# A change to a kernel

A Trainium2 kernel in Tile. Each change is traced through the code before it is run; then its result is given, and at the end why.

## The inputs

From the reference program:

~~~python
D_MODEL = 1024
BATCH = 1
SEQ = 512
DEPTH = 1
CHUNK = 64
N_PREV_CHUNKS = 8
BAND = (N_PREV_CHUNKS + 1) * CHUNK
HEAD_DIM = 64
H_A = 8
H_B = 4
V_DIM_B = 2 * HEAD_DIM
W_A = H_A * HEAD_DIM
QK_B = H_B * 2 * HEAD_DIM
W_B = H_B * V_DIM_B
REL_CLIP = 128
N_REL = 2 * REL_CLIP + 1
ROT_DIM = HEAD_DIM // 4
ROPE_THETA = 500000.0
D_FF = 4 * D_MODEL
Q_BLOCK = 128
LN_EPS = 1e-5
RMS_EPS = 1e-5
NEG_INF = -1e30
DEEPNORM_ALPHA = (2.0 * DEPTH) ** 0.25
DEEPNORM_BETA = (8.0 * DEPTH) ** -0.25
N_GATES = 2
IN_COLS = 3 * W_A + 2 * QK_B + W_B + N_GATES * D_MODEL
GDN_HEADS = 4
GDN_HEAD_DIM = 128
GDN_WIDTH = GDN_HEADS * GDN_HEAD_DIM
GDN_CONV = 4
GDN_CHUNK = 64
DIL_HEADS = 8
DIL_HEAD_DIM = 64
DIL_WIDTH = DIL_HEADS * DIL_HEAD_DIM
DIL_PATTERNS = ((128, 1), (512, 4), (2048, 16))
BAND_BLOCK = 128
MIX_WIDTH = GDN_WIDTH + DIL_WIDTH
IN_COLS_2 = 3 * GDN_WIDTH + GDN_WIDTH + 2 * GDN_HEADS + 3 * DIL_WIDTH
D_FF_2 = 2816
FFN_CONV = 3
EPS = 1e-6
_drawn_inputs = setup_inputs
def setup_inputs(seed=0):
    out = dict(first_inputs(seed))
    for name, value in second_inputs(seed + 1).items():
        if name != "x":
            out[name + "_2"] = value
    return out
def setup_inputs(seed=0):
    import zlib
    import numpy as np
    out = dict(_drawn_inputs(seed))
    spreads = {}
    factors = {'b_gate': 5.35,
     'rel_bias': 2.824,
     'lambda_q1': 64.0,
     'lambda_q2': 3.346,
     'lambda_k2': 5.142,
     'subln_g': 3.553,
     'norm1_w_2': 3.73,
     'gdn_norm_w_2': 6.157,
     'norm2_w_2': 10.81,
     'final_norm_w_2': 8.017}
    for name, (base, spread) in spreads.items():
        noise = np.random.default_rng([zlib.crc32(name.encode()), seed]).standard_normal(out[name].shape)
        drawn = base * np.exp(spread * noise) if base else spread * noise
        out[name] = __import__('jax').numpy.asarray(drawn.astype(out[name].dtype))
    for name, factor in factors.items():
        out[name] = (out[name] * factor).astype(out[name].dtype)
    return out
~~~

## The kernel

This version passes the check below. Parts that the changes do not touch are left out, as marked.

~~~python
import math
from contextlib import ExitStack
import numpy as np
import concourse.bass as bass
import concourse.tile as tile
from concourse import mybir
F32 = mybir.dt.float32
F32R = mybir.dt.float32r
I32 = mybir.dt.int32
AF = mybir.ActivationFunctionType
ALU = mybir.AluOpType
AX = mybir.AxisListType
PSUM = bass.MemoryType.PSUM
P = 128
S = 512
D = 1024
ALPHA = 2.0 ** 0.25
BIG = 1.0e30
C_BG = 0
C_SUB = C_BG + 16
C_ROT = C_SUB + 1
C_CQ = C_ROT + 4
C_CF = C_CQ + 12 * 4
C_GN = C_CF + 44 * 3
N_COLS = C_GN + 1
N_MASKS = 2 * P + 2 + 64 + 2 * P
LIMIT = {"T": 4, "PT": 2, "ra": 3, "rb": 1, "sc": 2, "tr": 2, "pv": 1}
KN = {'ahead': 3, 'pu': 1.6, 'du': 1.4, 'tr': 1.8, 'gs': 1.0, 'gp': 1.3, 'so': 1.0, 'gf': 1.0, 'ch': 1.0, 'gg': 1.0, 'up': 1.0, 'cv': 1.0, 'ln': 1.0, 'gn': 1.0, 'ro': 1.6, 'a_gap': 6.4, 'd_gap': 5.5, 'l_gap': 4.6, 'p_gap': 4.5, 's_gap': 2.0, 'f_gap': 2.5, 'wlo': 1.2}
class Order:
    def __init__(self):
        self.clock, self.tasks, self.held, self.queues = 0.0, [], {}, {}
    def spawn(self, gen, wait=0.0):
        task = [self.clock + wait, gen]
        self.tasks.append(task)
        return task
    def defer(self, wait, fn):
        def one():
            fn()
            return
            yield
        return self.spawn(one(), wait)
    def step(self, task):
        try:
            task[0] = self.clock + next(task[1])
        except StopIteration:
            self.tasks.remove(task)
    def did(self):
        for task in list(self.tasks):
            if task in self.tasks and task[0] <= self.clock:
                self.step(task)
    def first(self):
        task = min(self.tasks, key=lambda x: x[0])
        self.clock = max(self.clock, task[0])
        if self.clock > 5000:
            raise RuntimeError(f"{self.held} {self.queues} " + str([g.gi_frame.f_locals.get("i") for _, g in self.tasks]) + str([(g.gi_code.co_name, g.gi_frame.f_lineno) for _, g in self.tasks]))
        self.step(task)
    def finish(self, tasks):
        while any(task in self.tasks for task in tasks):
            self.first()
    def ends(self, tasks):
        while any(task in self.tasks for task in tasks):
            yield 0.2
    def force(self, task):
        while task in self.tasks:
            self.step(task)
    def drain(self):
        while self.tasks:
            self.first()
    def lease(self, tag, n=1, urgent=False):
        queue, me = self.queues.setdefault(tag, []), object()
        queue.insert(0 if urgent else len(queue), me)
        while queue[0] is not me or self.held.get(tag, 0) + n > LIMIT[tag]:
            yield 0.1
        queue.pop(0)
        self.held[tag] = self.held.get(tag, 0) + n
    def grab(self, tag):
        while self.held.get(tag, 0) + 1 > LIMIT[tag]:
            self.first()
        self.held[tag] = self.held.get(tag, 0) + 1
    def free(self, tag, n=1):
        self.held[tag] -= n
class Halves:
    def __init__(self, tiles):
        self.tiles = tiles
    def __getitem__(self, key):
        p, k, t = key
        if isinstance(k, slice):
            return self.tiles[k.start // 4][p, k.start % 4:k.start % 4 + k.stop - k.start, t]
        return self.tiles[k // 4][p, k % 4, t]
class Weights:
    def __init__(self, tc, ctx, order, wts, raw_bufs=3, bufs=4, ahead=None):
        self.nc, self.order, self.wts, self.n = tc.nc, order, wts, wts.shape[0]
        self.raw_p = ctx.enter_context(tc.tile_pool(name="wraw", bufs=raw_bufs))
        self.hi_p = ctx.enter_context(tc.tile_pool(name="whi", bufs=bufs))
        self.lo_p = ctx.enter_context(tc.tile_pool(name="wlo", bufs=bufs))
        self.loaded = self.made = self.used = 0
        self.raw, self.parts, self.tasks = {}, {}, {}
        self.raw_bufs, self.ahead = raw_bufs, int(KN["ahead"])
    def load(self, upto):
        while self.loaded < min(upto, self.n):
            c = self.loaded
            t = self.raw_p.tile([P, 1024], F32, tag="raw", name=f"raw{c}")
            self.nc.sync.dma_start(out=t, in_=self.wts[c])
            self.raw[c] = t
            self.loaded += 1
    def make(self, upto):
        while self.made < min(upto, self.n):
            c = self.made
            self.made += 1
            self.load(c + 1)
            hi = self.hi_p.tile([P, 1024], F32R, tag="hi", name=f"whi{c}")
            lo = self.lo_p.tile([P, 1024], F32R, tag="lo", name=f"wlo{c}")
            self.parts[c] = (hi, lo)
            self.nc.scalar.copy(hi, self.raw[c])
            self.tasks[c] = self.order.defer(KN["wlo"], lambda c=c, hi=hi, lo=lo: self.rest(c, hi, lo))
    def rest(self, c, hi, lo):
        self.nc.vector.tensor_tensor(lo, self.raw.pop(c), hi.bitcast(F32), ALU.subtract)
        self.load(c + 1 + self.raw_bufs)
    def take(self, n):
        c = self.used
        self.make(c + (n if n > 1 else 1 + self.ahead))
        for i in range(n):
            self.order.force(self.tasks.pop(c + i))
        self.used += n
        return [self.parts.pop(c + i) for i in range(n)]
def build(tc, A):
    with ExitStack() as ctx:
        with tc.manual_schedule():
            body(tc, ctx, A)
def body(tc, ctx, A):
    nc = tc.nc
    out = A["out"]
    order = Order()
    spawn, defer, did, finish, drain = order.spawn, order.defer, order.did, order.finish, order.drain
    lease, grab, free = order.lease, order.grab, order.free
    W = Weights(tc, ctx, order, A["wts"])
    const = ctx.enter_context(tc.tile_pool(name="const", bufs=1))
    big = ctx.enter_context(tc.tile_pool(name="big", bufs=1))
    att = ctx.enter_context(tc.tile_pool(name="att", bufs=2))
    sm = ctx.enter_context(tc.tile_pool(name="sm", bufs=4))
    ps = ctx.enter_context(tc.tile_pool(name="ps", bufs=1, space=PSUM))
    dram = ctx.enter_context(tc.tile_pool(name="dr", bufs=1, space=bass.MemoryType.DRAM))
    tt, stt, ts_ = nc.vector.tensor_tensor, nc.vector.scalar_tensor_tensor, nc.vector.tensor_scalar
    act = nc.scalar.activation
    uid = [0]
    def nm(s):
        uid[0] += 1
        return f"{s}_{uid[0]}"
    def slot(tag, shape=(P, S), dt=F32):
        return big.tile(list(shape), dt, tag=tag, name=nm(tag))
    def tmp(tag, shape=(P, S), dt=F32):
        return att.tile(list(shape), dt, tag=tag, bufs=LIMIT[tag], name=nm(tag))
    def mm():
        return ps.tile([P, S], F32, tag="mm", bufs=3, name=nm("mm"))
    def bank(tag):
        return ps.tile([P, S], F32, tag=tag, bufs=LIMIT[tag], name=nm(tag))
    def small(tag, n=1, dt=F32, bufs=4):
        return sm.tile([P, n], dt, tag=tag, bufs=bufs, name=nm(tag))
    def mmul(o, l, r, start, stop):
        n = 1
        for d in r.shape[1:]:
            n *= d
        order.clock += max(n, 128) / 2400.0 * (1 if l.dtype == F32R else 4)
        nc.tensor.matmul(o, l, r, start=start, stop=stop)
    def transposes(o, srcs):
        for j, s in enumerate(srcs):
            order.clock += 0.109
            nc.tensor.transpose(o[:, j * P:(j + 1) * P], s, ident)
    def mm3(o, l, r, first, last):
        (lh, ll), (rh, rl) = l, r
        mmul(o, lh, rh, first, False)
        mmul(o, lh, rl, False, False)
        mmul(o, ll, rh, False, last)
    def proj_f(n, X, evac, kt=8, halves=None):
        def cols_of(s, k):
            return slice((s * kt + k) * P, (s * kt + k + 1) * P)
        j = 0
        if halves:
            ws = W.take(4)
            os = [mm(), mm(), mm(), bank("pv")]
            for half in range(2):
                halves[half]()
                ts = slice(256 * half, 256 * half + 256)
                for i in range(4):
                    wh, wl = ws[i]
                    for k in range(8):
                        c = cols_of(0, k)
                        mm3(os[i][:, ts], (wh[:, c], wl[:, c]), (X[0][:, k, ts], X[1][:, k, ts]), k == 0, k == 7)
                        if k % 2:
                            did()
                    if half:
                        W.make(W.used + i + 1)
                        evac(i, os[i])
            j = 4
        while j < n:
            (wh, wl), = W.take(1)
            for s in range(8 // kt):
                o = mm()
                for k in range(kt):
                    c = cols_of(s, k)
                    mm3(o, (wh[:, c], wl[:, c]), (X[0][:, k, :], X[1][:, k, :]), k == 0, k == kt - 1)
                    did()
                evac(j, o)
                j += 1
    def proj_t(parts, X, evac):
        n = sum(len(ks) // 2 for _, ks in parts)
        ws = W.take(n)
        for t in range(4):
            ts = slice(t * P, (t + 1) * P)
            i = 0
            for g, ks in parts:
                o = mm()
                for k0 in ks[::2]:
                    wh, wl = ws[i]
                    i += 1
                    for kk in range(2):
                        k = k0 + kk
                        c = slice(kk * S, (kk + 1) * S)
                        mm3(o, (X[0](k)[:, ts], X[1](k)[:, ts]), (wh[:, c], wl[:, c]), k == ks[0], k == ks[-1])
                        did()
                    if t == 3:
                        W.make(W.used + i)
                evac(g, t, o)
    def whole(X):
        return [(lambda k, x=x: x[:, k, :]) for x in X]
    def split(hi, lo, src):
        nc.scalar.copy(hi, src)
        tt(lo, src, hi.bitcast(F32), ALU.subtract)
    def rsqrt(v, n):
        b = small(f"rb{n}", n, I32, 1)
        ts_(b, v.bitcast(I32), 1, None, ALU.logical_shift_right)
        y = small(f"ry{n}", n, I32, 1)
        ts_(y, b, -1.0, float(0x5F3759DF), ALU.mult, ALU.add)
        y = y.bitcast(F32)
        for _ in range(3):
            t = small(f"rt{n}", n, F32, 1)
            tt(t, y, y, ALU.mult)
            stt(t, t, -0.5, v, ALU.mult, ALU.mult)
            y2 = small(f"rz{n}", n, F32, 3)
            stt(y2, t, 1.5, y, ALU.add, ALU.mult)
            y = y2
        return y
    xr = [slot("H6", (P, 4, S)), slot("H7", (P, 4, S))]
    W.load(1)
    for k in range(8):
        nc.sync.dma_start(out=xr[k // 4][:, k % 4, :], in_=A["xT"][k])
    W.load(3)
    ident = const.tile([P, P], F32, name="ident")
    nc.sync.dma_start(out=ident, in_=A["ident"])
    cols = const.tile([P, N_COLS], F32, name="cols")
    nc.sync.dma_start(out=cols, in_=A["cols"])
    X = [slot("Xh", (P, 8, S), F32R), slot("Xl", (P, 8, S), F32R)]
    W.make(1)
    finish(list(order.tasks))
    for k in range(8):
        split(X[0][:, k, :], X[1][:, k, :], xr[k // 4][:, k % 4, :])
    posi = slot("E0", (P, S), I32)
    nc.sync.dma_start(out=posi, in_=A["positions"].to_broadcast([P, S]))
    rope2 = slot("E2", (P, 4, S))
    ropeC, ropeS, lams, lpr = (rope2[:, i, :] for i in range(4))
    for i, n in enumerate(("lambda_q1", "lambda_k1", "lambda_q2", "lambda_k2")):
        nc.sync.dma_start(out=lams[:, i * 64:(i + 1) * 64], in_=A[n].to_broadcast([P, 64]))
    hb = const.tile([P, 16], F32, name="hb")
    lamn = const.tile([P, 1], F32, name="lamn")
    sub8 = const.tile([P, 1], F32, name="sub8")
    def tables():
        ts_(hb, cols[:, C_BG:C_BG + 16], 0.5, None, ALU.mult)
        ts_(sub8, cols[:, C_SUB:C_SUB + 1], 0.8, None, ALU.mult)
        taps = cols[:, C_CQ:C_CQ + 48]
        ts_(taps, taps, 0.5, None, ALU.mult)
        an = slot("E1", (P, 2, S))
        ang, nr = an[:, 0, :], an[:, 1, :]
        inv, sgn, rot, nrot = (cols[:, C_ROT + i:C_ROT + i + 1] for i in range(4))
        nc.vector.tensor_copy(ang, posi)
        ts_(ang, ang, inv, None, ALU.mult)
        magic = 1.5 * 2.0 ** 23
        ts_(nr, ang, 1.0 / (2 * math.pi), magic, ALU.mult, ALU.add)
        ts_(nr, nr, magic, None, ALU.subtract)
        yield 3
        rest = 2 * math.pi
        for bits in (8, 10, 24):
            e = math.floor(math.log2(rest))
            c = math.floor(rest / 2.0 ** (e - bits + 1)) * 2.0 ** (e - bits + 1) if bits < 24 else float(np.float32(rest))
            rest -= c
            stt(ang, nr, -c, ang, ALU.mult, ALU.add)
        yield 3
        pi = float(np.nextafter(np.float32(math.pi), np.float32(0)))
        ts_(ang, ang, pi, -pi, ALU.min, ALU.max)
        stt(nr, ang, -1.0, ang, ALU.mult, ALU.max)
        ts_(nr, nr, -1.0, math.pi / 2, ALU.mult, ALU.add)
        yield 4
        act(ropeS, ang, AF.Sin)
        act(ropeC, nr, AF.Sin)
        yield 3
        ts_(ropeS, ropeS, sgn, None, ALU.mult)
        ts_(ropeC, ropeC, rot, nrot, ALU.mult, ALU.add)
        ls = small("ls", 2, bufs=1)
        pr = lpr[:, :64]
        for i in range(2):
            nc.vector.tensor_tensor_reduce(pr, lams[:, i * 128:i * 128 + 64], lams[:, i * 128 + 64:i * 128 + 128],
                                           1.0, 0.0, ALU.mult, ALU.add, accum_out=ls[:, i:i + 1])
        yield 3
        act(ls, ls, AF.Exp)
        yield 2
        tt(lamn, ls[:, 1:2], ls[:, 0:1], ALU.subtract)
        ts_(lamn, lamn, -(0.8 - 0.6 * math.exp(0.0)), None, ALU.add)
    def score_max(T, sc, strip, m):
        N = T.shape[1]
        nc.vector.tensor_tensor_reduce(T, sc[:, :N], strip[:, S - N:], -1.0, 3.0e38, ALU.add, ALU.min, accum_out=m)
    def head_pair(N):
        n = 1 if N <= 256 else 2
        def heads(get):
            ts = [get() for _ in range(n)]
            return [ts[0][:, :N], ts[1][:, :N] if n == 2 else ts[0][:, N:2 * N]]
        return n, heads
    def pair_unit(i, hp, q, k, v, strips, pv, dst, may):
        N = (i + 1) * P
        n, heads = head_pair(N)
        two = (slice(0, 64), slice(64, 128))
        sc = []
        yield from lease("sc", 2)
        for r in two:
            sc.append(bank("sc"))
            mmul(sc[-1][:, :N], q[r, hp, i * P:(i + 1) * P], k[r, hp, :N], True, True)
        yield from lease("T", n)
        yield KN["pu"] * (0.3)
        m, sums, rs = small("m", 2), small("sums", 2), small("rs", 2)
        T = heads(lambda: tmp("T"))
        for e in range(2):
            score_max(T[e], sc[e], strips(2 * hp + e), m[:, e:e + 1])
        free("sc", 2)
        yield KN["pu"] * (0.2 + N / 480.0)
        for e in range(2):
            act(T[e], T[e], AF.Exp, bias=m[:, e:e + 1], scale=-1.0, accum_out=sums[:, e:e + 1])
        yield KN["pu"] * (0.5 + N / 600.0)
        nc.vector.reciprocal(rs, sums)
        for e in range(2):
            ts_(T[e], T[e], rs[:, e:e + 1], None, ALU.mult)
        yield KN["pu"] * (0.6 + N / 960.0)
        yield from lease("tr", n)
        tr = heads(lambda: bank("tr"))
        for e in range(2):
            transposes(tr[e], [T[e][:, jt * P:(jt + 1) * P] for jt in range(i + 1)])
        free("T", n)
        yield from lease("PT", n)
        yield KN["pu"] * (0.2)
        PT = heads(lambda: tmp("PT"))
        nc.scalar.copy(PT[0], tr[0])
        nc.vector.tensor_copy(PT[1], tr[1])
        free("tr", n)
        yield KN["pu"] * (0.4 + N / 960.0)
        if i not in pv:
            pv[i] = None
            yield from lease("pv")
            pv[i] = [bank("pv"), 0]
        while pv[i] is None:
            yield 0.1
        o = pv[i][0]
        for jt in range(i + 1):
            for e, r in enumerate(two):
                c = slice((2 * hp + e) * 64, (2 * hp + e + 1) * 64)
                mmul(o[r, hp * P:(hp + 1) * P], v[:, jt, c], PT[e][:, jt * P:(jt + 1) * P], jt == 0, jt == i)
        free("PT", n)
        pv[i][1] += 1
        if pv[i][1] == 4:
            yield KN["pu"] * (0.2)
            while not may():
                yield 0.2
            ts = slice(i * P, (i + 1) * P)
            split(dst[0][:, :, ts], dst[1][:, :, ts], o.rearrange("p (j t) -> p j t", j=4))
            free("pv")
    def pair_attention(q, k, v, strips, dst, gap, may=lambda: True):
        pv, units = {}, []
        for i in range(4):
            for hp in range(4):
                units.append(spawn(pair_unit(i, hp, q, k, v, strips, pv, dst, may)))
                yield gap
        yield from order.ends(units)
    qa = slot("H0", (P, 4, S))
    ka = slot("H1", (P, 4, S))
    va = slot("H2", (P, 4, S))
    strips = slot("R", (P, 8, S))
    proj_f(4, X, lambda j, o: act(qa[:, j, :], o, AF.Copy, scale=0.125))
    for h in range(8):
        nc.sync.dma_start(out=strips[:, h, :], in_=A["rel"][h])
    nc.vector.memset(strips[0:64, :, 448:512], -BIG)
    tab = spawn(tables())
    proj_f(4, X, lambda j, o: nc.vector.tensor_copy(ka[:, j, :], o))
    proj_t([(0, range(8))], whole(X), lambda g, t, o: nc.scalar.copy(va[:, t, :], o))
    finish([tab])
    OA = [slot("E0", (P, 4, S), F32R), slot("E1", (P, 4, S), F32R)]
    attn_a = spawn(pair_attention(qa, ka, va, lambda h: strips[:, h, :], OA, KN["a_gap"]))
    qb = slot("H4", (P, 4, S))
    kb = slot("H5", (P, 4, S))
    vb = slot("H6", (P, 4, S))
    perm = list(range(8, 16)) + list(range(8)) + list(range(16, 32))
    def rope(dst, scale):
# ... lines 398 to 401 left out
            def rest():
                yield KN["ro"] * (0.8)
                d = dst[:, j, :]
                b = tmp("rb")
                nc.vector.stream_shuffle(b, a, perm)
                tt(d, a, ropeC, ALU.mult)
                free("ra")
                tt(b, b, ropeS, ALU.mult)
                tt(d, d, b, ALU.add)
# ... lines 411 to 415 left out
    gates = {}
    gt = [slot("H3", (P, 4, S)), slot("H7", (P, 4, S))]
    def gate(n):
        def evac(j, o):
            j += n
            g = gt[j // 4][:, j % 4, :]
            act(g, o, AF.Tanh, bias=hb[:, j:j + 1], scale=0.5)
            gates[j] = g
        return evac
    OB = []
    def diff_unit(i, h, pv, keep):
        N = (i + 1) * P
# ... lines 428 to 434 left out
        yield KN["du"] * (0.3)
        m, s2, c = small("m", 2), small("s2"), small("c")
        if i not in keep:
            keep[i] = small("sums4", 4, bufs=2)
        sums = keep[i]
        s1 = sums[:, h:h + 1]
        T = heads(lambda: tmp("T"))
# ... lines 442 to 448 left out
        nc.vector.reciprocal(c, s2)
        ts_(c, c, s1, lamn, ALU.mult, ALU.mult)
        stt(T[0], T[1], c, T[0], ALU.mult, ALU.add)
        yield KN["du"] * (0.8 + N / 960.0)
# ... lines 453 to 458 left out
        PT = tmp("PT")
        nc.scalar.copy(PT[:, :N], tr[:, :N])
        free("tr")
        yield KN["du"] * (0.3 + N / 1200.0)
        if i not in pv:
            pv[i] = None
            yield from lease("pv")
            pv[i] = [bank("pv"), 0]
        while pv[i] is None:
            yield 0.1
        o = pv[i][0]
# ... lines 470 to 476 left out
        yield KN["du"] * (0.2)
        rs, ss = small("rs4", 4), small("ss", 4)
        nc.vector.reciprocal(rs, sums)
        O = tmp("ra")
        O3 = O.rearrange("p (h d) -> p h d", h=4)
        tt(O3, o.rearrange("p (h d) -> p h d", h=4), rs.to_broadcast([P, 4, P]), ALU.mult)
        free("pv")
        yield KN["du"] * (1.0)
        for j in range(4):
            act(tmp("rb")[:, :P], O3[:, j, :], AF.Square, accum_out=ss[:, j:j + 1])
        yield KN["du"] * (1.2)
        ts_(ss, ss, 1.0 / 128, 1e-5, ALU.mult, ALU.add)
        r = rsqrt(ss, 4)
        tt(O3, O3, r.to_broadcast([P, 4, P]), ALU.mult)
        yield KN["du"] * (3.5)
        yield from lease("tr")
# ... lines 493 to 502 left out
    def diff_attention(gap):
        pv, keep = {}, {}
        yield from order.ends([attn_a])
        maskb = slot("R")
        keep["mask"] = maskb
        nc.vector.memset(maskb, 0.0)
        nc.vector.memset(maskb[0:64, 448:512], -BIG)
        OB.extend(slot(n, (P, 4, S), F32R) for n in ("H2", "E2"))
        for i in range(4):
            for h in range(4):
                spawn(diff_unit(i, h, pv, keep))
                yield gap
    spawn(diff_attention(KN["d_gap"]))
    proj_f(4, X, gate(0))
    finish([attn_a])
    gt += [slot("H0", (P, 4, S)), slot("H1", (P, 4, S))]
    proj_f(4, X, gate(4))
    proj_f(8, X, gate(8))
    proj_f(8, OA, lambda j, o: stt(gates[j], gates[j], 1.0, o, ALU.add, ALU.mult), kt=4)
    drain()
    xt = slot("R", (P, 4, D))
    nc.gpsimd.dma_start(out=xt, in_=A["x"].rearrange("b (t p) d -> p (b t) d", p=P))
    Mt = [[slot(n, (P, 4, S), F32R) for n in a] for a in (("H4", "H5"), ("H6", "E0"))]
    M = [lambda k, m=m: m[k // 4][:, k % 4, :] for m in Mt]
    def merge(j, o):
        g = gates[8 + j]
        stt(g, g, 1.0, o, ALU.add, ALU.mult)
        tt(g, g, gates[j], ALU.add)
        def rest():
            yield 1.4
            act(M[0](j), g, AF.Copy, scale=0.5)
            yield 0.6
            stt(M[1](j), g, 0.5, M[0](j).bitcast(F32), ALU.mult, ALU.subtract)
        merged.append(spawn(rest()))
# ... lines 537 to 539 left out
    def rows(tag, *names):
        t = slot(tag, (P, len(names), D))
        for i, n in enumerate(names):
            nc.gpsimd.dma_start(out=t[:, i, :], in_=A[n].to_broadcast([P, D]))
        return [t[:, i, :] for i in range(len(names))]
    epss = const.tile([P, 2], F32, name="epss")
    nc.vector.memset(epss[:, 0:1], 1e-5)
    nc.vector.memset(epss[:, 1:2], 1e-6)
    def inv_root(v, scale, eps, res):
        m, q, r, t = (small(f"ir{i}") for i in range(4))
        ts_(m, v, scale, 1e-5 if eps == 0 else 1e-6, ALU.mult, ALU.add)
        act(q, v, AF.Sqrt, bias=epss[:, eps:eps + 1], scale=scale)
        yield KN["ln"] * (0.3)
        nc.vector.reciprocal(r, q)
        ts_(t, r, r, m, ALU.mult, ALU.mult)
        ts_(t, t, -0.5, 1.5, ALU.mult, ALU.add)
        tt(res, t, r, ALU.mult)
    def layer_norm(y, g, b, st):
        mv, r = small("mv", 2), small("lnr")
        nc.vector.bn_aggr(mv, st)
        yield KN["ln"] * (0.2)
        yield from inv_root(mv[:, 1:2], 1.0, 0, r)
        for c in range(2):
            c = slice(c * S, (c + 1) * S)
            stt(y[:, c], y[:, c], mv[:, 0:1], g[:, c], ALU.subtract, ALU.mult)
            stt(y[:, c], y[:, c], r, b[:, c], ALU.mult, ALU.add)
    def rms(y, o, w):
        ss, r = small("rss"), small("rsr")
        act(o, y, AF.Square, accum_out=ss)
        yield KN["ln"] * (1.0)
        yield from inv_root(ss, 1.0 / D, 1, r)
        for c in range(2):
            c = slice(c * S, (c + 1) * S)
            stt(o[:, c], y[:, c], r, w[:, c], ALU.mult, ALU.mult)
    def to_f(y, dst, t):
        ts = slice(t * P, (t + 1) * P)
        for c in range(2):
            yield from lease("sc")
            tr = bank("sc")
            transposes(tr, [y[:, (4 * c + j) * P:(4 * c + j + 1) * P] for j in range(4)])
            split(dst[0][:, 4 * c:4 * c + 4, ts], dst[1][:, 4 * c:4 * c + 4, ts], tr.rearrange("p (j t) -> p j t", j=4))
            free("sc")
    def add_scaled(dst, scale, then=None):
        def evac(g, t, o):
            d = dst[:, t, g * S:(g + 1) * S]
            stt(d, d, scale, o, ALU.mult, ALU.add)
            if then:
                then(g, t)
        return evac
    def each_tile(steps, X, st=None):
        items = {}
        def then(g, t):
            if st:
                nc.vector.bn_stats(st[t][:, 6 * g:6 * g + 6], xt[:, t, g * S:(g + 1) * S])
            if g == 1:
                items[t] = spawn(steps(t, X), 1.4)
        return then, [lambda: finish([items[0], items[1]]), lambda: finish([items[2], items[3]])]
    g1, b1 = rows("E1", "ln1_g", "ln1_b")
    st = [small(f"bn{t}", 12, bufs=1) for t in range(4)]
    X = [slot("Xh", (P, 8, S), F32R), slot("Xl", (P, 8, S), F32R)]
    def ln1(t, X):
        yield from layer_norm(xt[:, t, :], g1, b1, st[t])
        yield KN["ln"] * (2.6)
        yield from to_f(xt[:, t, :], X, t)
# ... lines 604 to 608 left out
    def hidden(k, n):
        if n % 4 == 0:
            grp[0] = [slot(f"H{n // 4 + 4 * a}", (P, 4, S), F32R) for a in range(2)]
        hid[k] = [g[:, n % 4, :] for g in grp[0]]
        return hid[k]
# ... lines 614 to 619 left out
            def rest():
                yield 0.8
                yield from lease("T")
                q = tmp("T")
                tt(q, r, r, ALU.mult)
                free("ra")
                yield 0.8
                nc.scalar.copy(hi, q)
                yield 0.8
                tt(lo, q, hi.bitcast(F32), ALU.subtract)
                free("T")
# ... lines 631 to 641 left out
    x2 = dram.tile([P, 4, D], F32, name="x2")
    hn = slot("E0", (P, 2, D))
    X = [slot("Xh", (P, 8, S), F32R), slot("Xl", (P, 8, S), F32R)]
    st = [small(f"bn{t}", 12, bufs=1) for t in range(4)]
    def ln2(t, X):
        yield from layer_norm(xt[:, t, :], g2, b2, st[t])
        yield KN["ln"] * (2.3)
        nc.sync.dma_start(out=x2[:, t, :], in_=xt[:, t, :])
        yield from rms(xt[:, t, :], hn[:, t % 2, :], w1)
        yield KN["ln"] * (1.6)
        yield from to_f(hn[:, t % 2, :], X, t)
# ... lines 653 to 657 left out
    def conv(o, c, taps, y):
        act(y, o, AF.Copy, scale=cols[:, c + taps - 1:c + taps])
        yield KN["cv"] * (0.7)
        for d in range(1, taps):
            w = cols[:, c + taps - 1 - d:c + taps - d]
            stt(y[:, d:], o[:, :S - d], w, y[:, d:], ALU.mult, ALU.add)
    misc, fixed = {}, [0]
    def second_inputs():
        m = slot("R", (P, 4 * D))
        at = 0
        for n, w in (("z", 4 * S), ("state", S), ("decayed", S), ("cst", N_MASKS), ("fixed", 4 * D)):
            misc[n] = m[:, at:min(at + w, 4 * D)]
            at += w
        nc.gpsimd.dma_start(out=misc["cst"], in_=A["masks"])
    def keep(w):
        fixed[0] += w
        return misc["fixed"][:, fixed[0] - w:fixed[0]]
    halfs = [slice(0, 64), slice(64, 128)]
    G = {}
# ... lines 677 to 703 left out
    def qkv_a(j, o):
        rows_done.append(spawn(to_rows(j, o)))
        if j == 3:
            spawn(gdn_scalars())
    def rep_t(v):
        return v.rearrange("p (o d) -> p o d", o=1).to_broadcast([P, 4, 64])
    def bc(v, h, n):
        return v.rearrange("p (t h) -> p t h", t=4)[:, :, h].to_broadcast([P, 4, n])
    def gdn_scalars():
        def v3(t):
            return t.rearrange("p (t h) -> p t h", t=4)
        def rep_h(v):
            return v.rearrange("p (o h) -> p o h", o=1).to_broadcast([P, 4, 4])
        nc.scalar.copy(wbh, wba)
        yield KN["gs"] * (1.3)
# ... lines 719 to 735 left out
        ba3 = o[:, 0:32].rearrange("p (t c) -> p t c", t=4)
        ts_(v3(beta), ba3[:, :, 0:4], -1.0, 80.0, ALU.mult, ALU.min)
        tt(v3(x), ba3[:, :, 4:8], rep_h(dtb), ALU.add)
        free("pv")
# ... lines 740 to 745 left out
        z, z2, p, g = keep(16), keep(16), keep(16), keep(16)
        ts_(beta, beta, 1.0, None, ALU.add)
        nc.vector.reciprocal(beta, beta)
        ts_(z, ax, 2.0, None, ALU.add)
        nc.vector.reciprocal(z, z)
        tt(z, z, ax, ALU.mult)
        tt(z2, z, z, ALU.mult)
        ts_(p, z2, 1.0 / 17, None, ALU.mult)
        yield KN["gs"] * (1.5)
        for d in (15, 13, 11, 9, 7, 5, 3):
            stt(p, p, 1.0 / d, z2, ALU.add, ALU.mult)
        yield KN["gs"] * (1.5)
        stt(p, p, 1.0, z, ALU.add, ALU.mult)
        ts_(x, x, 0.0, None, ALU.max)
        stt(p, p, 2.0, x, ALU.mult, ALU.add)
        stt(v3(g), v3(p), -1.0, rep_h(nea), ALU.mult, ALU.mult)
# ... lines 762 to 778 left out
    def gdn_pairs():
# ... lines 780 to 783 left out
        G["KQ"] = slot("E2", (P, 2, 8, 2, 64))
        ts_(ssq, ssq, 1e-6, None, ALU.add)
        r = rsqrt(ssq, 32)
        ts_(r[:, 0:16], r[:, 0:16], 128.0 ** -0.5, None, ALU.mult)
        yield 2.5
        for t in range(4):
            for a, x in ((1, kT), (0, qT)):
                n = 16 * a + 4 * t
                tt(x[:, t], x[:, t], r[:, n:n + 4].to_broadcast([P, 4, P]), ALU.mult)
            yield 1.3
        for h in range(4):
# ... lines 795 to 798 left out
    def gdn_pair(h):
# ... lines 800 to 804 left out
        for t in range(4):
            n = 4 * t + h
            for r in halfs:
                mmul(o[r, t * 64:(t + 1) * 64], G["g"][r, n:n + 1].to_broadcast([64, 64]), cum[r, r], True, True)
        ok = bank("tr")
        transposes(ok, [kT[:, t, h, :] for t in range(4)])
        oq = bank("tr")
        transposes(oq, [qT[:, t, h, :] for t in range(4)])
        qd = tmp("T", (P, 4, P))
        nc.gpsimd.tensor_tensor(qd, qT[:, :, h, :], bc(G["gam"], h, P), ALU.mult)
        yield KN["gp"] * (0.2)
        tt(at, o[:, 0:256].rearrange("p (t d) -> p t d", t=4), bc(G["gc"], h, 64), ALU.subtract)
# ... lines 817 to 823 left out
        yield KN["gp"] * (0.4)
        nc.gpsimd.tensor_tensor(at, at, bc(G["beta"], h, 64), ALU.mult)
        yield from lease("sc", 1, True)
        o = bank("sc")
# ... lines 828 to 842 left out
    ld = [dram.tile([P, 16, 16], F32, name=f"ld{i}") for i in range(3)]
    def blocks_of(x):
        x3 = x.rearrange("p h t d -> p (h t) d")
        for i in range(8):
            b = 16 * i % x3.shape[2]
            yield slice(16 * i, 16 * i + 16), x3[16 * i:16 * i + 16, :, b:b + 16]
    def level(h, s):
        nc.gpsimd.tensor_tensor(G["C"][:, h].rearrange("p t (a d) -> p t a d", a=2),
                                G["Lt"][:, h].rearrange("p t (o d) -> p t o d", o=1).to_broadcast([P, 4, 2, 64]),
                                lev[s].rearrange("p (o a d) -> p o a d", o=1, a=2).to_broadcast([P, 4, 2, 64]), ALU.mult)
    def gdn_blocks():
        yield 0.6
# ... lines 855 to 870 left out
        nc.vector.memset(tb.rearrange("p i c -> p (i c)")[:, 0:256:17], 1.0)
        ts_(blk, blk, -1.0, None, ALU.mult)
        for i in range(1, 16):
            w = m[:, 0:i, 0:i]
            tt(w, tb[:, 0:i, 0:i].rearrange("p j c -> p c j"),
               blk[:, 0:i, i].rearrange("p (o j) -> p o j", o=1).to_broadcast([P, i, i]), ALU.mult)
            nc.vector.tensor_reduce(tb[:, i, 0:i], w, AX.X, ALU.add)
            if i % 4 == 3:
                yield 0.8 + i * 0.08
        free("ra", 2)
        nc.vector.tensor_copy(ub, tb.rearrange("p i c -> p c i"))
        yield 0.5
        for i, x in enumerate((tb, ub)):
            nc.sync.dma_start(out=ld[1 + i], in_=x)
        free("PT")
        for i, y in enumerate((T, U)):
            for r, y_ in blocks_of(y):
                nc.sync.dma_start(out=y_, in_=ld[1 + i][r].rearrange("u i c -> i u c"))
        yield 7.5
        sols = []
        for h in range(4):
            sols.append(spawn(gdn_solve(h)))
            yield KN["s_gap"]
        yield from order.ends(sols)
        G["solved"] = True
        G["uv"] = slot("E2", (P, 4, 4, P))
        ends = []
        for h in range(4):
            ends.append(spawn(gdn_finish(h)))
            yield KN["f_gap"]
        yield from order.ends(ends)
        G["chain"] = spawn(gdn_chain())
    def gdn_solve(h):
        C, U, T = (G[n][:, h] for n in "CUT")
        def prod(lhs, rhs):
            o = bank("sc").rearrange("p (t d) -> p t d", t=4)
            for t in range(4):
                mmul(o[:, t, :], lhs[:, t, :], rhs[:, t, :], True, True)
            return o
        yield from lease("T", 1, True)
        x = tmp("T", (P, 4, P))
        for s in range(2):
            yield from lease("sc", 1, True)
            o = prod(C, T)
            if s == 0:
                level(h, 1)
            yield KN["so"] * (0.2)
            nc.scalar.copy(x, o)
            free("sc")
            yield KN["so"] * (0.8)
            yield from lease("sc", 2 - s, True)
            o = prod(x, U)
            if s == 0:
                o2 = prod(U, x)
            yield KN["so"] * (0.2)
            tt(U, U, o, ALU.subtract)
            free("sc")
            if s == 0:
                tt(T, T, o2, ALU.subtract)
                free("sc")
                yield KN["so"] * (1.3)
        free("T")
    def gdn_finish(h):
        U, WQ = G["U"], G["WQ"][h]
        yield from lease("T", 1, True)
        yield from lease("tr", 1, True)
        gk = tmp("T", (P, 4, P))
        tt(gk, kT[:, :, h, :], bc(G["gam"], h, P), ALU.mult)
        nc.gpsimd.tensor_tensor(kT[:, :, h, :], kT[:, :, h, :], bc(G["ke"], h, P), ALU.mult)
        o = bank("tr")
        for t in range(4):
            mmul(o[:, t * P:(t + 1) * P], U[:, h, t, :], vT[:, t, h, :], True, True)
        yield KN["gf"] * (0.6)
        nc.scalar.copy(G["uv"][:, :, h, :], o.rearrange("p (t d) -> p t d", t=4))
        free("tr")
        yield from lease("sc", 1, True)
        o = bank("sc").rearrange("p (t d) -> p t d", t=4)
        for t in range(4):
            mmul(o[:, t, :], gk[:, t, :], U[:, h, t, :], True, True)
        free("T")
        yield KN["gf"] * (0.2)
        nc.scalar.copy(WQ[:, :, 0:64], o[:, :, 0:64])
        nc.vector.tensor_copy(WQ[:, :, 192:256], o[:, :, 64:128])
        free("sc")
    second_inputs()
    rows_done = []
    cst = misc["cst"]
    cum, ones = cst[:, 0:P], cst[:, P:2 * P]
    first, second = (cst[:, 2 * P + i:2 * P + i + 1].to_broadcast([P, P]) for i in range(2))
    neg, *lev = (cst[:, 258 + a:258 + b] for a, b in ((0, 64), (64, 192), (192, 320)))
    dtb, alog, ssq = keep(4), keep(4), keep(32)
    nc.gpsimd.dma_start(out=dtb, in_=A["dt_bias_2"].to_broadcast([P, 4]))
    nc.gpsimd.dma_start(out=alog, in_=A["a_log_2"].to_broadcast([P, 4]))
    qT, kT, vT = G["qkv"] = [slot(f"H{i}", (P, 4, 4, P)) for i in range(3)]
    baf = big.tile([8, S], F32, tag="H3", name="baf")
    wba = keep(64)
    wbh = sm.tile([P, 64], F32R, tag="wbh", bufs=1, name="wbh")
    wbl = sm.tile([P, 64], F32R, tag="wbl", bufs=1, name="wbl")
    nc.gpsimd.dma_start(out=wba, in_=A["w_ba"])
    proj_f(12, X, qkv_a, halves=halves)
    qd = slot("H4", (P, 4, S))
    kd = slot("H5", (P, 4, S))
    vd = slot("H6", (P, 4, S))
    proj_f(4, X, lambda j, o: act(qd[:, j, :], o, AF.Copy, scale=0.125))
    proj_f(4, X, lambda j, o: nc.vector.tensor_copy(kd[:, j, :], o))
    def gdn_chain():
        uv, kend = G["uv"], kT
        u_all = slot("H0", (P, 4, 4, P))
        og = G["og"] = slot("H2", (P, 4, S))
        normed = []
        state, decayed = misc["state"], misc["decayed"]
        st4 = state.rearrange("p (h d) -> p h d", h=4)
        nc.vector.memset(state, 0.0)
        ge3 = G["ge"].rearrange("p (a t h) -> p a t h", a=2, t=4)
        for n in range(8):
            t, a = n // 2, n % 2
            r, ro = halfs[a], halfs[1 - a]
            u = u_all[r, t]
            yield from lease("sc", 1, True)
            o = bank("sc")
            o3 = o.rearrange("p (h d) -> p h d", h=4)
            for h in range(4):
                mmul(o3[:, h, :], G["WQ"][h][:, t, a * P:(a + 1) * P], st4[:, h, :], True, True)
            nc.gpsimd.tensor_tensor(decayed.rearrange("p (h d) -> p h d", h=4), st4,
                                    ge3[:, a, t, :].to_broadcast([P, 4, P]), ALU.mult)
            yield KN["ch"] * (0.2)
            tt(u, uv[r, t], o3[r], ALU.subtract)
            nc.scalar.copy(og[ro, t, :], o[ro, :])
            free("sc")
            yield KN["ch"] * (0.8)
            if n < 7:
                yield from lease("tr", 1, True)
                s = bank("tr")
                for h in range(4):
                    mmul(s[:, h * P:(h + 1) * P], kend[r, t, h, :], u[:, h, :], True, True)
                yield KN["ch"] * (0.2)
                tt(state, decayed, s, ALU.add)
                free("tr")
            yield from lease("sc", 1, True)
            o = bank("sc")
            for h in range(4):
                mmul(o[ro, h * P:(h + 1) * P], G["at"][r, h, t, :], u[:, h, :], True, True)
            yield KN["ch"] * (0.4)
            tt(og[ro, t, :], og[ro, t, :], o[ro, :], ALU.add)
            free("sc")
            if a:
                normed.append(spawn(gdn_norm(t), 0.8))
        yield from order.ends(normed + z_done)
        OA.extend(slot(n, (P, 4, S), F32R) for n in ("H0", "H1"))
        gated = []
        for t in range(4):
            gated.append(spawn(gdn_gate(t)))
            yield 1.0
        yield from order.ends(gated)
    def gdn_norm(t):
        og = G["og"][:, t, :]
        ss = small("gss", 4)
        for h in range(4):
            act(tmp("rb")[:, :P], og[:, h * P:(h + 1) * P], AF.Square, accum_out=ss[:, h:h + 1])
        yield KN["gn"] * (1.2)
        ts_(ss, ss, 1.0 / 128, 1e-6, ALU.mult, ALU.add)
        r = rsqrt(ss, 4)
        ts_(r, r, 0.5, None, ALU.mult)
        yield KN["gn"] * (0.8)
        o3 = og.rearrange("p (h d) -> p h d", h=4)
        tt(o3, o3, r.to_broadcast([P, 4, P]), ALU.mult)
    def gdn_gate(t):
        og = G["og"]
        yield from lease("tr", 1, True)
        yield from lease("ra", 1, True)
        tr = bank("tr")
        transposes(tr, [og[:, t, j * P:(j + 1) * P] for j in range(4)])
        yield KN["gg"] * (0.2)
        tr4 = tr.rearrange("p (j a t) -> p j a t", j=4, a=2)
        q = tmp("ra", (P, 4, 2, 64))
        z4 = szF.rearrange("p j (t a d) -> p j t a d", t=4, a=2)[:, :, t]
        for a in range(2):
            stt(q[:, :, a, :], tr4[:, :, 1 - a, :], cols[:, C_GN:C_GN + 1], z4[:, :, a, :], ALU.mult, ALU.mult)
        free("tr")
        yield KN["gg"] * (0.8)
        ts = slice(t * P, (t + 1) * P)
        q = q.rearrange("p j a t -> p j (a t)")
        nc.scalar.copy(OA[0][:, :, ts], q)
        yield KN["gg"] * (0.6)
        tt(OA[1][:, :, ts], q, OA[0][:, :, ts].bitcast(F32), ALU.subtract)
        free("ra")
    def silu_z(j, o):
        grab("ra")
        a = tmp("ra")
        act(a, o, AF.Tanh, scale=0.5)
        def rest():
            yield 0.7
            stt(szF[:, j, :], a, 1.0, o, ALU.add, ALU.mult)
            free("ra")
        z_done.append(spawn(rest()))
    def dilated():
        while "solved" not in G:
            yield 0.2
        strip = G["Lt"].rearrange("p h t d -> p (h t d)")[:, 0:S]
        nc.gpsimd.dma_start(out=strip, in_=A["strip"])
        yield 2.0
        yield from pair_attention(qd, kd, vd, lambda h: strip, OB, KN["l_gap"], lambda: "z" in G)
    z_done, OA, OB = [], [], []
    szF = misc["z"].rearrange("p (j t) -> p j t", j=4)
    proj_t([(0, range(8))], whole(X), lambda g, t, o: nc.scalar.copy(vd[:, t, :], o))
    spawn(dilated())
    proj_f(4, X, silu_z)
    G["z"] = True
    o = slot("Xh", (P, 2, 4, S), F32R)
    OB.extend(o[:, i] for i in range(2))
    xt = slot("Xl", (P, 4, D))
    nc.sync.dma_start(out=xt, in_=x2)
    while "chain" not in G:
        order.first()
    finish([G["chain"]])
    proj_t([(g, range(4)) for g in range(2)], whole(OA), add_scaled(xt, 1.0))
    drain()
    w2, = rows("H2", "norm2_w_2")
    hn = slot("E2", (P, 2, D))
    X = [Halves([slot(n, (P, 4, S), F32R) for n in a]) for a in (("E0", "E1"), ("H3", "H7"))]
    def rms2(t, X):
        yield from rms(xt[:, t, :], hn[:, t % 2, :], w2)
        yield KN["ln"] * (1.5)
        yield from to_f(hn[:, t % 2, :], X, t)
    then, halves = each_tile(rms2, X)
    proj_t([(g, range(4)) for g in range(2)], whole(OB), add_scaled(xt, 1.0, then))
    gate_y = [None]
    def up_tile(j, o, k, parts):
        yield from lease("T")
        y = tmp("T")
        yield from conv(o, C_CF + 3 * (k + 22 * (j % 2)), 3, y)
        yield KN["up"] * (1.6)
        if j % 2 == 0:
            act(y, y, AF.Silu)
            gate_y[0] = y
            return
        hi, lo = parts
        tt(y, y, gate_y[0], ALU.mult)
        free("T")
        yield KN["up"] * (0.8)
        nc.scalar.copy(hi, y)
        yield KN["up"] * (0.7)
        tt(lo, y, hi.bitcast(F32), ALU.subtract)
        free("T")
    def up(k0):
        def evac(j, o):
            k = k0 + j // 2
            todo.append(spawn(up_tile(j, o, k, hidden(k, k - k0) if j % 2 else None)))
        return evac
    proj_f(24, X, up(0), halves=halves)
    finish(todo)
    for g in range(2):
        for k0 in (0, 6):
            proj_t([(g, range(k0, k0 + 6))], hf, add_scaled(xt, 1.0))
    w3, = rows("R", "final_norm_w_2")
    proj_f(20, X, up(12))
    finish(todo)
    y = slot("Xh", (P, 2, D))
    def final(t, X):
        yield from rms(xt[:, t, :], y[:, t % 2, :], w3)
        nc.sync.dma_start(out=out.rearrange("b (t p) d -> p (b t) d", p=P)[:, t, :], in_=y[:, t % 2, :])
    then, _ = each_tile(final, None)
    proj_t([(0, range(12, 18))], hf, add_scaled(xt, 1.0))
    proj_t([(0, range(18, 22)), (1, range(12, 14))], hf, add_scaled(xt, 1.0))
    proj_t([(1, range(14, 22))], hf, add_scaled(xt, 1.0, then))
    drain()
def host(inputs):
    import numpy as np
    I = {k: np.asarray(v) for k, v in inputs.items()}
    chunks = []
    def f8(w, c0, n):
        for j in range(n):
            a = w[:, c0 + j * P:c0 + (j + 1) * P].reshape(8, P, P)
            chunks.append(a.transpose(1, 0, 2).reshape(P, 1024))
    def f4(w):
        for j in range(w.shape[1] // 256):
            a = w[:, j * 256:(j + 1) * 256].reshape(4, P, 2, P)
            chunks.append(a.transpose(1, 2, 0, 3).reshape(P, 1024))
    def tt(w, c0, groups, ks):
        for g in range(groups):
            for k in list(ks)[::2]:
                a = w[k * P:(k + 2) * P, c0 + g * S:c0 + (g + 1) * S].reshape(2, P, S)
                chunks.append(a.transpose(1, 0, 2).reshape(P, 1024))
    w = I["w_in"][0]
    f8(w, 0, 4)
    f8(w, 512, 4)
    tt(w, 1024, 1, range(8))
    f8(w, 1536, 4)
    f8(w, 2048, 4)
    tt(w, 2560, 1, range(8))
    f8(w, 5120 - 2048, 16)
    f4(I["w_branch_a"][0])
    f4(I["w_branch_b"][0])
    tt(I["w_out"][0], 0, 2, range(8))
    for half in range(2):
        f8(I["w_ff1"][0], 2048 * half, 16)
        tt(I["w_ff2"][0], 0, 2, range(16 * half, 16 * half + 16))
    w = I["w_in_2"][0]
    f8(w, 0, 12)
    f8(w, 2056, 8)
    tt(w, 3080, 1, range(8))
    f8(w, 1536, 4)
    w_ba = w[:, 2048:2056].reshape(8, P, 8).transpose(1, 0, 2).reshape(P, 64)
    tt(I["w_out_2"][0], 0, 2, range(4))
    tt(I["w_out_2"][0], 0, 2, range(4, 8))
    w = I["w_up_2"][0]
    for k0, k1 in ((0, 12), (12, 22)):
        for k in range(k0, k1):
            f8(w, k * P, 1)
            f8(w, 2816 + k * P, 1)
        if k0 == 0:
            tt(I["w_down_2"][0], 0, 2, range(k0, k1))
    tt(I["w_down_2"][0], 0, 1, range(12, 22))
    tt(I["w_down_2"][0], 512, 1, range(12, 22))
    def taps(v):
        return v.reshape(v.shape[0], -1, P).transpose(2, 1, 0).reshape(P, -1)
    def per(v):
        return v.reshape(-1, P).T
    f = np.arange(0, 16, 2, dtype=np.float32) / np.float32(16)
    inv = np.power(np.float32(500000.0), -f).astype(np.float32)
    rot = np.zeros((P, 4), np.float32)
# ... lines 1192 to 1211 left out
    A = {
# ... lines 1213 to 1228 left out
def kernel(**inputs):
# ... lines 1230 to 1235 left out
    for name, a in host(inputs).items():
        arrays[f"in_{name}_dram"] = a
        aps[name] = nc.dram_tensor(f"in_{name}_dram", a.shape, _mybir.dt.from_np(a.dtype), kind="ExternalInput").ap()
    aps["out"] = nc.dram_tensor("out_0_dram", (1, S, D), F32, kind="ExternalOutput").ap()
# ... lines 1240 to 1244 left out
~~~

## The check

Each version is built for the chip and then run in the instruction-level simulator with its race detector on. The run must end, and the outputs must be finite and agree with the reference within bounds. A version can fail by a data race, a semaphore race, a deadlock, NaN or inf, wrong values, a read of memory that it has not written, or a refusal by the build. The simulator fills memory that was never written with NaN and refuses most reads of bytes that still belong to an earlier tile. Tile gives a tile its slot at its first write; tiles of one tag take their slots in the order in which the code first writes them, while other ready work may be reordered; a deadlock over slots is found when the kernel is built.

## Change 1, to the kernel above

~~~diff
--- before.py
+++ after.py
@@ -226,7 +226,9 @@
     def split(hi, lo, src):
         nc.scalar.copy(hi, src)
         tt(lo, src, hi.bitcast(F32), ALU.subtract)
-    def rsqrt(v, n):
+    def rsqrt(v, n, eng=None):
+        if eng is not None:
+            return rsqrt_on(eng, v, n)
         b = small(f"rb{n}", n, I32, 1)
         ts_(b, v.bitcast(I32), 1, None, ALU.logical_shift_right)
         y = small(f"ry{n}", n, I32, 1)
@@ -239,6 +241,18 @@
             y2 = small(f"rz{n}", n, F32, 3)
             stt(y2, t, 1.5, y, ALU.add, ALU.mult)
             y = y2
+        return y
+    def rsqrt_on(eng, v, n):
+        y, t, h = small(f"gy{n}", n, I32), small(f"gt{n}", n), small(f"gh{n}", n)
+        eng.tensor_scalar(y, v.bitcast(I32), 1, None, ALU.logical_shift_right)
+        eng.tensor_scalar(y, y, -1.0, float(0x5F3759DF), ALU.mult, ALU.add)
+        eng.tensor_scalar(h, v, -0.5, None, ALU.mult)
+        y = y.bitcast(F32)
+        for _ in range(3):
+            eng.tensor_tensor(t, y, y, ALU.mult)
+            eng.tensor_tensor(t, t, h, ALU.mult)
+            eng.tensor_scalar(t, t, 1.5, None, ALU.add)
+            eng.tensor_tensor(y, y, t, ALU.mult)
         return y
     xr = [slot("H6", (P, 4, S)), slot("H7", (P, 4, S))]
     W.load(1)
@@ -1028,12 +1042,10 @@
         for h in range(4):
             act(tmp("rb")[:, :P], og[:, h * P:(h + 1) * P], AF.Square, accum_out=ss[:, h:h + 1])
         yield KN["gn"] * (1.2)
-        ts_(ss, ss, 1.0 / 128, 1e-6, ALU.mult, ALU.add)
-        r = rsqrt(ss, 4)
-        ts_(r, r, 0.5, None, ALU.mult)
-        yield KN["gn"] * (0.8)
+        nc.gpsimd.tensor_scalar(ss, ss, 4.0 / 128, 4e-6, ALU.mult, ALU.add)
+        r = rsqrt(ss, 4, nc.gpsimd)
         o3 = og.rearrange("p (h d) -> p h d", h=4)
-        tt(o3, o3, r.to_broadcast([P, 4, P]), ALU.mult)
+        nc.gpsimd.tensor_tensor(o3, o3, r.to_broadcast([P, 4, P]), ALU.mult)
     def gdn_gate(t):
         og = G["og"]
         yield from lease("tr", 1, True)
~~~

### Trace

1. The diff, hunk by hunk.
- Hunk 1: `rsqrt` gains `eng=None` and hands over to `rsqrt_on(eng, v, n)` when it is set.
- Hunk 2: new `rsqrt_on`, with SBUF tiles of tags `gy4` (I32), `gt4`, `gh4` (F32), each [128, 4], default `bufs=4`, pool `sm`. It issues three `tensor_scalar`, then three rounds of four instructions, on `eng`.
- Hunk 3: in `gdn_norm`, the scaling of `ss`, the root and the product into `o3` move to `nc.gpsimd`; the constants become `4.0 / 128, 4e-6`; the `0.5` multiply and the second `yield` are removed.

2. Do other callers change? `rsqrt(ss, 4)` in `diff_unit` and `rsqrt(ssq, 32)` in `gdn_pairs` pass no `eng`, so they emit the VectorE sequence unchanged. Tags `rb4`, `ry4`, `rt4`, `rz4` lose the four users from `gdn_norm` and gain none.

3. Is the folded constant right? Before: r = 0.5 · (s/128 + 1e-6)^(-1/2). After: (4s/128 + 4e-6)^(-1/2) = (4 · (s/128 + 1e-6))^(-1/2) = 0.5 · (s/128 + 1e-6)^(-1/2). For s = 128: before 0.5 · 1.000001^(-1/2) ≈ 0.5; after 4.000004^(-1/2) ≈ 0.5. The two agree.

4. Is the Newton round the same? Old: t = y·y; t = (t · -0.5) · v; y2 = (t + 1.5) · y. New: h = -0.5 · v; t = y·y; t = t·h; t = t + 1.5; y = y·t. Both give y · (1.5 - 0.5 · v · y²). By hand for v = 4.0: bits 0x40800000, shifted 0x20400000, 0x5F3759DF - 0x20400000 = 0x3EF759DF ≈ 0.48311. Round 1: y² = 0.23340, times h = -2 gives -0.46679, t = 1.03321, y = 0.49915. Round 2: y² = 0.24915, t = 1.00170, y = 0.499998. Round 3 reaches 0.5 to fp32 rounding. The in-place forms name identical in and out patterns, with no partial overlap.

5. Who writes each new name before its first read? `y` is written whole by the shift; `h` by `tensor_scalar(h, v, -0.5, ...)` before `tensor_tensor(t, t, h)`; `t` by `tensor_tensor(t, y, y)` in the first round. `ss` columns 0 to 3 are written by the four `act(..., accum_out=ss[:, h:h + 1])`. Nothing unwritten is read.

6. Slots and space. `gdn_norm` is spawned `if a:`, at n = 1, 3, 5, 7, so t = 0 to 3: four calls, four tiles per new tag, four buffers. No tile ever waits for a slot, so these tags add no cycle. At 32 bytes per padded slot the growth is 3 · 4 · 32 = 384 bytes per partition, and `rz4` and its fellows stay allocated for `diff_unit`. The total cannot be formed, since several allocations are in omitted lines.

7. Memory spaces. `ss`, `y`, `t`, `h` come from `sm` and `og` is `slot("H2", (P, 4, S))`, all SBUF. The Trainium skill, "GPSIMD Engine Reference", states that this engine has no PSUM access; no moved operand lies there. The broadcast form `r.to_broadcast([P, 4, P])` steps only free dimensions over four elements of the same partition.

8. Ordering across engines. Writers of `og[:, t, :]`: `nc.scalar.copy(og[ro, t, :], o[ro, :])` and `tt(og[ro, t, :], og[ro, t, :], o[ro, :], ALU.add)` at n = 2t and 2t + 1, both emitted before the spawn. The ScalarE squares read it, then GpSimd rewrites it. The reader `transposes(tr, [og[:, t, ...]])` in `gdn_gate` is emitted after `order.ends(normed + z_done)`. All accesses go through pool tiles, so Tile records the dependencies; the change adds no semaphore of its own. The removed `yield` only set a delay on the emission clock and carried no lease or free.

9. Ordering within GpSimd. The same skill page warns that consecutive Pool instructions do not order the eight cores against each other. Every tile here spans partitions 0 to 127 on both sides, so core k reads only the 16 partitions it wrote itself, and Tile tracks those read-after-write edges too.

10. Neighbours on the Pool queue. The seventeen new instructions per call (1 + 3 + 12 + 1) land between the `decayed` products of `gdn_chain`. The first waits on the ScalarE squares, which were emitted earlier; the next `decayed` product stands behind it. Can a square depend on that later product? It needs `og[:, t, :]` and the single `rb` slot, whose previous holder is an earlier square. Every edge points backward in emission order, so the chain is delayed but not blocked. The shift of emission times is absorbed by the `lease` counters of the attention units.

11. Legality of the new instructions on GpSimd. The printed code uses `nc.gpsimd` for `tensor_tensor` with `ALU.mult`, and DMA. Three forms are new:
- `tensor_scalar` on fp32 with immediates, `mult` and `add`: ordinary elementwise arithmetic.
- `tensor_scalar(y, y, -1.0, float(0x5F3759DF), mult, add)` on I32 in and out: the GPSIMD page says the ordinary path computes in fp32. 0x5F3759DF lies between 2^30 and 2^31, where the fp32 spacing is 128, a seed error near 1.5e-5 relative, removed by three rounds.
- `eng.tensor_scalar(y, v.bitcast(I32), 1, None, ALU.logical_shift_right)`: a raw-bit shift on 32-bit integers.

12. Can Pool execute that shift? The Trainium skill, "DVE: scalar operands, raw-bit mode, write accounting and state across instructions", describes exact logical shifts as a raw-bit mode of the Vector engine's stream converters. For GpSimd the only exact integer form named is a `TENSOR_TENSOR` add of one 32-bit dtype; on a shift in `tensor_scalar` there the Trainium skill does not say. The fp32 path cannot stand in: `ss` as I32 is about 1.08e9 for v = 4.0, far above 2^24, and a shift has no fp32 form. The line thus asks for a Vector-mode operation on an engine documented with an fp32 elementwise path. No printed line closes this: `rsqrt_on` sends the shift to `eng` without a fallback, on all four calls, whatever the schedule.

13. Weighing. Arithmetic (steps 3, 4), first writes (5), slots (6) and ordering (8 to 10) close on printed lines. Two points stay open, both met at build time: the shift on GpSimd (12) and, less likely, 384 more bytes in an SBUF of unknown fill (6). If the build accepts the shift as a true bit shift, the version computes the same values and passes; the riskiest access would then be the GpSimd write of `o3`, closed by `order.ends(normed + z_done)` and tile tracking. The forecast, with moderate confidence, is that the build refuses the integer shift on the Pool engine before any simulation starts.

Verdict before the run: the build refuses it (chance of passing: 40 in 100).

### Result

The version was refused by the build.

~~~text
AssertionError: tensor_scalar on nc.gpsimd: op0=logical_shift_right and op1=bypass must each be one of bypass, add, subtract, mult, max, min, is_equal, is_gt, is_ge, is_le, is_lt, the Pool engine's TENSOR_SCALAR op set (neuron-cc: NCC_IXCG966 "Instruction engine check failed (Pool)"; a bit-vector op pair is a Vector-engine-only form there, NCC_IBIR766). not_equal and the bit-vector ops run on nc.vector.tensor_scalar; divide, pow, mod and abs_max on neither engine's tensor_scalar
  line 44, in step: task[0] = self.clock + next(task[1])
  line 1046, in gdn_norm: r = rsqrt(ss, 4, nc.gpsimd)
  line 231, in rsqrt: return rsqrt_on(eng, v, n)
  line 247, in rsqrt_on: eng.tensor_scalar(y, v.bitcast(I32), 1, None, ALU.logical_shift_right)
~~~

## Trying a fix

Step 12 found it: `rsqrt_on` sends `ALU.logical_shift_right` to `nc.gpsimd` through `eng`. The message's line 247 is that shift, reached from 1046 and 231; its op lies outside Pool's TENSOR_SCALAR set. The repair must issue this line alone on VectorE, through `ts_`.

~~~diff
--- before.py
+++ after.py
@@ -245,5 +245,5 @@
     def rsqrt_on(eng, v, n):
         y, t, h = small(f"gy{n}", n, I32), small(f"gt{n}", n), small(f"gh{n}", n)
-        eng.tensor_scalar(y, v.bitcast(I32), 1, None, ALU.logical_shift_right)
+        ts_(y, v.bitcast(I32), 1, None, ALU.logical_shift_right)
         eng.tensor_scalar(y, y, -1.0, float(0x5F3759DF), ALU.mult, ALU.add)
         eng.tensor_scalar(h, v, -0.5, None, ALU.mult)
~~~

The shift becomes the form `rsqrt` already issues on VectorE; every other moved `tensor_scalar` uses `mult` or `add`, which the message lists. New are two crossings per call, Pool to VectorE on `ss` and back on `y`, both through pool tiles that Tile tracks and both pointing backward in emission order. No tile is added. The remaining risk is the I32 `mult`, `add` line on Pool, not reached before, and the unseen SBUF total. A pass is likely. Chance of passing: 85 in 100.

The patched version passed the check.

The run confirms that moving the shift alone off Pool is enough, not that it is the only repair, as the word "must" above has it: the I32 `mult`, `add` line and the rest of `rsqrt_on` pass there, though the version was not run on a chip. For the check the patch cures the fault. It gives up one instruction per call of the move to Pool and adds the two crossings that the data need. The shift in `rsqrt` was on VectorE already, so no other printed place needs mending.

## Why change 1 failed

The rule comes from the build: an op of `tensor_scalar` on `nc.gpsimd` has to belong to the Pool engine's set, which holds arithmetic and comparisons but no bit-vector op. Before the change the same shift was legal, because `rsqrt` issues it through `ts_`, which is `nc.vector.tensor_scalar`. The Trainium skill, "DVE: scalar operands, raw-bit mode, write accounting and state across instructions", describes logical shifts as exact in VectorE's raw-bit mode.

On a chip. The build refuses this version, so no program exists and nothing reaches a chip.

The trace in hindsight. Step 12 decided it, by inference; the message supplies the op set.

Step 10, "the next `decayed` product stands behind it", fails for t = 3: that call is spawned at the end of n = 7, after the last product. Its account of the previous holder of `rb` rested partly on left-out lines.

The space doubt of step 6 is settled: the patched version keeps `gy4`, `gt4` and `gh4` and builds. Step 11's view of the I32 `mult`, `add` line on GpSimd is borne out too: the patched version runs that line there, and its values agree with the reference within bounds.

To carry over. When a `tensor_scalar` moves from VectorE to GpSimd, check each ALU op against the Pool set (bypass, add, subtract, mult, max, min and the comparisons other than not_equal). In `tensor_scalar`, a bit-vector op such as `logical_shift_right` is a VectorE-only form.
